# A change to a kernel

A Trainium2 kernel in raw Bass. Each change is traced through the code before it is run; then its result is given, and at the end why.

## The inputs

From the reference program:

~~~python
D_MODEL = 1024
BATCH = 1
SEQ = 256
DEPTH = 2
MLA_HEADS = 8
MLA_NOPE = 64
MLA_ROPE = 32
MLA_V = 64
MLA_QK = MLA_NOPE + MLA_ROPE
MLA_Q_RANK = 256
MLA_KV_RANK = 128
ROPE_THETA = 10000.0
Q_BLOCK = 128
MOBA_HEADS = 8
MOBA_HEAD_DIM = 64
MOBA_W = MOBA_HEADS * MOBA_HEAD_DIM
MOBA_BLOCK = 256
MOBA_TOPK = 3
MOBA_Q_CHUNK = 16
S5_GROUP = 16
S5_GROUPS = D_MODEL // S5_GROUP
S5_STATE = 64
S5_CHUNK = 128
DT_MIN = 1e-3
DT_MAX = 1e-1
D_FF = 4 * D_MODEL
EPS = 1e-6
N_EVEN = (DEPTH + 1) // 2
N_ODD = DEPTH // 2
IN_SIZES = [MLA_Q_RANK, MLA_KV_RANK, MLA_ROPE, MOBA_W, MOBA_W, MOBA_W]
IN_COLS = sum(IN_SIZES)
IN_SPLITS = [int(v) for v in np.cumsum(IN_SIZES)[:-1]]
MIX_WIDTH = MLA_HEADS * MLA_V + MOBA_W
DEPTH_2 = 1
D_MIX = D_MODEL
CONV_CH = D_MIX // 2
CONV_GROUPS = 8
CONV_K = 3
N_HEADS = 8
N_KV_HEADS = 2
HEAD_DIM = 64
ATTN_WIDTH = N_HEADS * HEAD_DIM
KV_WIDTH = N_KV_HEADS * HEAD_DIM
IN_WIDTH = 3 * CONV_CH + ATTN_WIDTH + 2 * KV_WIDTH
WINDOW = 128
BLOCK = 128
def setup_inputs(seed=0):
    out = dict(first_inputs(seed))
    for name, value in second_inputs(seed + 1).items():
        if name != "x":
            out[name + "_2"] = value
    return out
def setup_inputs(seed=0):
    import zlib
    import numpy as np
    out = dict(_drawn_inputs(seed))
    spreads = {}
    factors = {'mix_norm_g': 5.642,
     'g_cq': 8.0,
     'g_ckv': 8.0,
     'g_qn_mla': 8.0,
     'g_kn_mla': 8.0,
     'g_qn_moba': 8.0,
     'g_kn_moba': 8.0,
     'lam_re': 64.0,
     'lam_im': 30.368,
     'log_dt': 34.544,
     'b_re': 40.392,
     'b_im': 41.152,
     'c_re': 42.0,
     'c_im': 40.736,
     'b_ada_2': 3.953,
     'norm1_g_2': 2.674,
     'q_norm_g_2': 8.0,
     'k_norm_g_2': 8.0,
     'sinks_2': 200.0,
     'rel_bias_2': 11.591,
     'conv_out_g_2': 102.439,
     'attn_out_g_2': 100.492,
     'norm2_g_2': 30.16,
     'ffn_norm_g': 4.872,
     'peer_wq_2': 3.788,
     'peer_keys_2': 3.868,
     'peer_u_2': 4.853,
     'peer_v_2': 3.876}
    for name, (base, spread) in spreads.items():
        noise = np.random.default_rng([zlib.crc32(name.encode()), seed]).standard_normal(out[name].shape)
        drawn = base * np.exp(spread * noise) if base else spread * noise
        out[name] = jnp.asarray(drawn.astype(out[name].dtype))
    for name, factor in factors.items():
        out[name] = (out[name] * factor).astype(out[name].dtype)
    return out
~~~

## The kernel

This version passes the check below. Parts that the changes do not touch are left out, as marked.

~~~python
import math
from contextlib import ExitStack
import concourse.bass as bass
from concourse import mybir
import numpy as np
ALU = mybir.AluOpType
ACT = mybir.ActivationFunctionType
AX = mybir.AxisListType
F32 = mybir.dt.float32
F32R = mybir.dt.float32r
U32 = mybir.dt.uint32
I32 = mybir.dt.int32
NEG = -1.0e30
# ... lines 14 to 20 stand in the diff
N_EARLY = 42
ND = 168
LAST_ROWS = 8
LAST_PARTS = 128 // LAST_ROWS
OFF_X = 0
OFF_RING = 32768
OFF_XR = OFF_RING + NRAW * UNIT
OFF_GB = OFF_XR + 2048
OFF_HN = OFF_GB + 2048
OFF_SM = OFF_HN + 2048
def small_layout():
    cols = [("ident", 128), ("mixg", 16), ("lre", 32), ("lim", 32), ("ldt", 32), ("cmask", 128), ("iota", 128), ("bones", 128), ("ones", 1), ("eps", 1),
            ("cos", 32), ("sin", 32), ("iota16", 16), ("starts", 16), ("i32", 32),
            ("ffng", 16), ("n1g", 8), ("n2g", 8), ("gcq", 2), ("gckv", 1),
            ("gqmla", 1), ("gkmla", 1), ("gqmoba", 1), ("gkmoba", 1), ("qng", 1), ("kng", 1),
            ("bada", 32), ("bgate", 8), ("convw", 12), ("convg", 4), ("attng", 4),
            ("sinks", 8)]
    at, out = 0, {}
    for name, n in cols:
        out[name] = (at, n)
        at += n
    return out, at
SML, SMN = small_layout()
SM_FIRST = 240
OFF_ST = OFF_SM + SMN
NST = 480
OFF_SCR = OFF_ST + NST
WORDS = OFF_SCR + 512
def pair_rows():
    at, out = 0, []
    for first, last, width in ((0, 1, 16), (1, 4, 8), (4, 8, 4), (8, 16, 1)):
        out.append((first, last, width, at))
        at += (last - first) * width
    return out, at
PAIR_ROWS, N_PAIRS = pair_rows()
class Signal:
    counted = False
    def __init__(self, sem):
        self.sem, self.n, self.at = sem, 0, {}
    def __call__(self, *event):
        self.n += 1
        if event:
            assert not Signal.counted or self.at[event] == self.n, event
            self.at[event] = self.n
        return self.sem, 1
    def __getitem__(self, event):
        event = event if isinstance(event, tuple) else (event,)
        return self.sem, self.at[event] if Signal.counted else 1
class Bank(Signal):
    def take(self, e, *use):
        if self.n:
            e.wait_ge(self.sem, self.n)
        self(*use)
    def empty(self, e):
        if self.n:
            e.wait_ge(self.sem, self.n)
class StandIn:
    def __getattr__(self, name):
        return self
    def __call__(self, *args, **kwargs):
        return self
def weave(main, side):
    for _ in main:
        next(side, None)
def abreast(*gens):
    gens = list(gens)
    while gens:
        for g in list(gens):
            try:
                next(g)
            except StopIteration:
                gens.remove(g)
        yield
def run(steps):
    for _ in steps:
        pass
def build(nc, T, out):
    with ExitStack() as ctx:
        build_in(ctx, nc, T, out)
def build_in(ctx, nc, T, out):
    ar = ctx.enter_context(nc.sbuf_tensor("arena", [128, WORDS], F32))
    act_hl = ctx.enter_context(nc.sbuf_tensor("act_hi_lo", [128, 4096], F32R))
    hth, htl = act_hl[:, 0:2048], act_hl[:, 2048:4096]
    wh = ctx.enter_context(nc.sbuf_tensor("w_hi", [128, NHL * CUT], F32R))
    wl = ctx.enter_context(nc.sbuf_tensor("w_lo", [128, NHL * CUT], F32R))
    ps = [ctx.enter_context(nc.psum_tensor(f"ps{i}", [128, 512], F32)) for i in range(8)]
    signals = []
    def sem(name):
        return ctx.enter_context(nc.semaphore(name))
    def signal(name, kind=Signal):
# ... lines 111 to 117 stand in the diff
    ssm_in, win_in, out_done = sem("ssm_in"), sem("window_bias_in"), sem("out_done")
    gather_in = [sem(f"gather_in{i}") for i in range(4)]
    ada_in = [sem(f"ada_in{i}") for i in range(4)]
    cond_in, keys_in = sem("cond_in"), sem("keys_in")
    w_used = signal("weights_used")
    turned = signal("turned")
    mm_done = signal("matmul_done")
    u_done = signal("up_units_done")
    bank = [signal(f"bank{i}_empty", Bank) for i in range(8)]
    hi_cut = signal("weights_hi")
    ahi_cut = signal("act_hi_cut")
    squared = signal("squared")
    rooted = signal("rooted")
    copied = signal("copied")
    exped = signal("exped")
    bent = signal("bent")
    tab_a = signal("tables_scalar")
    lo_cut = signal("weights_lo")
    alo_cut = signal("act_lo_cut")
    alo_pool = signal("act_lo_cut_pool")
    stats = signal("stats")
    scaled = signal("scaled")
    shifted = signal("shifted")
    diagonal = signal("diagonal")
    gains = signal("gains")
    roped = signal("roped")
    masked = signal("masked")
    shared = signal("shared")
    x_added = signal("x_added")
    ada_v = signal("ada_vector")
    relu2 = signal("relu_squared")
    tab_v = signal("tables_vector")
    ssm_v = signal("ssm_vector")
    filled = signal("filler_zeros")
    glu_v = signal("glu_vector")
    conv_v = signal("conv_vector")
    pick_v = signal("pick_vector")
    ones_v = signal("one_hots_vector")
    gated = signal("gated")
    rows_v = signal("rows_vector")
    tab_p = signal("tables_pool")
    conv_p = signal("conv_pool")
    win_p = signal("window_pool")
    ones_p = signal("one_hots_pool")
    def V(off, *dims, p0=0, p1=128):
        n = 1
        for d in dims:
            n *= d
        ap = ar[p0:p1, off:off + n]
        if len(dims) == 2:
            ap = ap.rearrange("p (a b) -> p a b", a=dims[0])
        elif len(dims) == 3:
            ap = ap.rearrange("p (a b c) -> p a b c", a=dims[0], b=dims[1])
        return ap
    def sm(name, p1=128):
        o, n = SML[name]
        return ar[0:p1, OFF_SM + o:OFF_SM + o + n]
    def B(ap, shape):
        return ap.to_broadcast(list(shape))
    def pb(i, *dims):
        n = 1
        for d in dims:
            n *= d
        ap = ps[i][:, 0:n]
        if len(dims) == 2:
            ap = ap.rearrange("p (a b) -> p a b", a=dims[0])
        elif len(dims) == 3:
            ap = ap.rearrange("p (a b c) -> p a b c", a=dims[0], b=dims[1])
        return ap
    places = {}
    def stat(name, n):
        if name not in places:
            places[name] = sum(m for _, m in places.values()), n
            assert sum(m for _, m in places.values()) <= NST - 32
        o = OFF_ST + places[name][0]
        return ar[:, o:o + n]
    plan = []
    for j, n in enumerate((512, 512, 512, 416)):
        plan += [(f"w_in{j}", T[f"w_in{j}"][u], 2 * n, 2) for u in range(4)]
    plan += [("w_o", T["w_o"][u], UNIT, 2) for u in range(8)]
    for layer in range(2):
        plan += [(f"ff1_{layer}", T["w_ff1"][layer, u], UNIT, 2) for u in range(32)]
        plan += [(f"ff2_{layer}", T["w_ff2"][layer, u], UNIT, 2) for u in range(32)]
        if layer == 0:
            plan += [("w_glu", T["w_glu"][u], UNIT, 2) for u in range(16)]
    plan += [("w_qkv", T["w_qkv0"][u], UNIT, 2) for u in range(4)]
    plan += [("w_qkv", T["w_qkv1"][u], 512, 2) for u in range(4)]
    plan += [("w_conv", T["w_conv"][u], UNIT, 2) for u in range(12)]
    plan += [("w_out", T["w_out"][u], UNIT, 2) for u in (0, 2, 3, 4, 6, 1, 7, 5)]
    plan += [("peer_wq", T["peer_wq"][u], UNIT, 2) for u in range(16)]
    plan += [("peer_u", T["peer_u"][u], UNIT, 0) for u in range(128)]
    plan += [("peer_v", T["peer_v"][u], UNIT, 2) for u in range(128)]
    chunks = [(i, c) for i, x in enumerate(plan) for c in range(x[3])]
    end = {}
    for n, (i, _) in enumerate(chunks):
        end[plan[i][0]] = n + 1
    last_cut = {i: n for n, (i, _) in enumerate(chunks)}
# ... lines 215 to 231 stand in the diff
    def raw_in(i):
        _, landed, count, _ = raw_place(i)
        return landed, 16 * count
    def raw_piece(n):
        i, c = chunks[n]
        w = plan[i][2] // plan[i][3]
        return raw(i)[:, c * w:(c + 1) * w]
    def cut_places(n):
        i, _ = chunks[n]
        w = plan[i][2] // plan[i][3]
        o = (n % NHL) * CUT
        return wh[:, o:o + w], wl[:, o:o + w]
    POOL_LOWS = (2, 5)
    ident = sm("ident")
    xr = V(OFF_XR, 2, 1024)
    hn = V(OFF_HN, 2, 1024)
    HH = hth[:, :].rearrange("p (a b) -> p a b", a=8)
    HL = htl[:, :].rearrange("p (a b) -> p a b", a=8)
    HQ = [(hth[:, 512 * q:512 * (q + 1)].rearrange("p (m t) -> p m t", m=2),
           htl[:, 512 * q:512 * (q + 1)].rearrange("p (m t) -> p m t", m=2)) for q in range(4)]
    HQB = act_hl[:, :].rearrange("p (h q m t) -> p q m h t", h=2, q=4, m=2)
    got_small, got_rest = (small_in, 16), (rest_in, 16)
    got_rank = (rank_in, 32)
    got_ssm = (ssm_in, 64)
    got_win = (win_in, 32)
    X_BANK = {0: (4, 5, 6, 7), 1: (4, 5, 6, 7), 3: (2, 3, 6, 7)}
    def scale_at(s):
        return V(OFF_HN + 1536 if s == 2 else OFF_SCR, 2, 128)
    def turned_x(s, k):
        return pb(X_BANK[s][k // 2], 2, 2, 128)[:, k % 2]
    def x_gain(s):
        return sm("mixg")[:, 0:8] if s == 0 else sm("ffng")[:, 4 * (s - 1):4 * (s - 1) + 8]
    RANK = 28800
    PROJ, QM, KV, KF, OO = 0, 3904, 5440, 7488, 9024
    QT1, KT1, QT2, KT2, SC = 11072, 13120, 15168, 17216, 19264
    proj = V(PROJ, 2, 1952)
    in_w = (512, 512, 512, 416)
    in_bank = (0, 2, 6, 0)
    cT = V(SC, 3, 256)
    qm = V(QM, 2, 768)
    kv = V(KV, 2, 1024)
    q4 = qm.rearrange("p t (h d) -> p t h d", h=8)
    kf4 = V(KF, 2, 8, 96)
    kr4 = proj[:, :, 384:416].rearrange("p t (a d) -> p t a d", a=1)
    kv4 = kv.rearrange("p t (h d) -> p t h d", h=8)
    qt1, kt1, qt2, kt2 = V(QT1, 8, 256), V(KT1, 8, 256), V(QT2, 8, 256), V(KT2, 8, 256)
    ATT_ST = 24576
    ident_r, mask_r = HH[:, 7, 0:128], HL[:, 7, :].rearrange("p (a b) -> p a b", a=2)
    SQ_MOBA, SQ_K, SQ_Q = (SC + 3072, SC + 3584), SC + 3072, SC + 4608
    def moba_rows(which, t):
        return proj[:, t, 416 + 512 * which:928 + 512 * which]
    less_sinks = stat("less sinks", 8)
    def unit(K, hs, t, qt, kt, d, v, o, bias=None, sink=None, kv_head=None):
        ks = hs if kv_head is None else (kv_head, kv_head)
        return dict(K=K, q=[qt[0:d, h, t * 128:(t + 1) * 128] for h in hs], k=[kt[0:d, h, 0:K] for h in ks],
                    v=v, o=o, bias=bias, sink=sink, less_sink=less_sinks[:, hs[0]:hs[0] + 2])
    units0 = []
    for fam in range(2):
        qt, kt, d = ((qt1, kt1, 96), (qt2, kt2, 64))[fam]
        for hp in range(4):
            for t in range(2):
                hs = (2 * hp, 2 * hp + 1)
                if fam == 0:
                    vv = [[kv4[:, kb, h, 64:128] for kb in range(2)] for h in hs]
                else:
                    vv = [[proj[:, kb, 1440 + 64 * h:1504 + 64 * h] for kb in range(2)] for h in hs]
                units0.append(unit(128 * (t + 1), hs, t, qt, kt, d, vv, [x[:, 4 * fam + hp, t * 128:(t + 1) * 128] for x in (HH, HL)]))
    pj2 = V(4096, 2, 768)
    WB = 16384
    wb = V(WB, 8, 256)
    CV, YC = 0, 14336
    cvT = V(CV, 12, 256)
    yT = V(YC, 4, 256)
    KT3, QT3 = 6144, 7168
    qt3, kt3 = V(QT3, 8, 256), V(KT3, 2, 256)
    oT2 = V(9216, 4, 256)
    units1 = []
    for hp in range(4):
        for t in range(2):
            so = OFF_SM + SML["sinks"][0] + 2 * hp
            kh = hp // 2
            units1.append(unit(128 * (t + 1), (2 * hp, 2 * hp + 1), t, qt3, kt3, 64,
# ... lines 314 to 318 left out
    def groups(gens):
        first, last = {0: 24, 4: 23, 6: 28, 2: 33}, {4: 29, 0: 28, 6: 32, 2: 37}
        made = {c: 0 for c in first}
        for n in range(40):
            for c in first:
                if n >= first[c] and (made[c] < 4 or n >= last[c]):
# ... lines 325 to 343 left out
    def att_steps(att, *stages):
        for step in range(att.n + N_STAGES - 1):
            for k, f in sorted(stages, key=lambda x: -x[0]):
                if 0 <= step - k < att.n:
                    f(step - k)
            yield
    head_banks = {}
    def head_bank(*key):
        if key not in head_banks:
            n = len(head_banks)
            head_banks[key] = 7 if key[0] == "moba" else (2, 3, 4, 5)[n % 4]
        return head_banks[key]
    modT = V(OFF_ST + NST - 32, 4, 8)
    gate_cols = stat("gate columns", 16)
    gb = V(OFF_GB, 1, 1024)
    ADA_PARTS = (2, 5, 0, 1, 3, 4)
    N_ADA = 48
    cond_rows, cond_bent = V(12288, 1024), V(13312, 1024)
    gate_wide = V(13312, 8, 128)
    def ada_slot(n):
        return V(8192 + 1024 * (n % 4), 1024)
    def ada_column(n):
        part, k = ADA_PARTS[n // 8], n % 8
        if n < 16:
            return gate_cols[:, n:n + 1]
        return modT[:, (0, 1, None, 2, 3)[part], k:k + 1]
    def ada_due(step):
        return min(N_ADA, 50 * (step + 1) // 64)
    GATE_WIDE, GATE_SPREAD, GATE_ADDED = {12: 0}, {13: 0}, {15: 0}
    last_gate = gate_cols[:, 8:16]
    SIN, SOUT, SOWN, SROT = 8192, 16384, 24576, 28672
    M_in = V(SIN, 32, 2, 128)
    M_out = V(SOUT, 32, 2, 128)
    M_own = V(SOWN, 32, 128)
    Er, Ei = V(SROT, 32, 64), V(OFF_GB, 32, 64)
    b5, c5 = V(SROT, 2, 32, 16), V(SROT + 1024, 2, 32, 16)
    TA, TB, SK, ST5 = 30720, OFF_SCR, 31232, 31360
    g5 = V(SOWN + 2048, 32, 16)
    masked_b = V(OFF_HN, 32, 2, 32)
    powers = [[V(SOWN + 1024 * w + 512 * ri, 8, 4, 16) for ri in range(2)] for w in range(2)]
    wide_b = V(SOWN + 2048, 8, 2, 128)
    i32, d_rows, g_rows = V(SK, 32), V(SK + 32, 32), V(SK + 64, 32)
    s5t = V(ST5, 44, 32)
    def mask(h, sign=1):
        o = SK + 96 + h + (2 if sign < 0 else 0)
        return ar[:, o:o + 1]
    def trow(k):
        return s5t[:, k, :]
    def prow(k):
        return s5t[:, k:k + 4, :].rearrange("p l q -> p q l")
    (PBR, PBI, PCR, PCI), FR, FI, R4 = (0, 4, 8, 12), 16, 22, 28
    chunk_u = V(0, 32, 64)
    decay = [V(TA, 8, 64), V(TB, 8, 64)]
    ident4 = sm("ident").rearrange("p (c j) -> p j c", j=4)
    def s5_turned(b):
        return [V(2048 + 512 * k, 8, 64) for k in range(4)]
    def s5_states(b):
        return [V(SIN + 2048 * b + 512 * k, 8, 64) for k in range(2)]
    def s5_backed(b):
        return [V(4096 + 2048 * (b % 2) + 512 * k, 8, 64) for k in range(4)]
    def s5_bent(b):
        return V(OFF_HN + 512 * b, 8, 64)
    def s5_turns(b):
        n = OFF_GB - SROT
        o = SROT - 20480 + 512 * b
        return V(20480, 2, n)[:, :, o:o + 512]
    X = V(0, 128, ND)
    hT5 = V(20480, 8, 256)
    QP, SCO = 28672, 24576
    hU = V(SCO, 8, ND)
    row_h = [V(SCO + 2048, 1024), V(SCO + 3072, 1024), V(22528, 1024), V(23552, 1024)]
    row_acc, row_out = row_h, V(0, 8, 256)
    ROW_FIRST = (0, 32, 64, 80, 80 + LAST_ROWS)
    ROW_SUMS = {(24, 0): (0, LAST_ROWS + 16), (48, 0): (1, LAST_ROWS + 48), (60, 0): (2, LAST_ROWS)}
    N_ROWS = ROW_FIRST[4]
    row_g, row_a = [stat(f"rows {n}", N_ROWS) for n in ("gates", "products")]
    row_at = V(OFF_SM + SML["lre"][0], 96)[:, 0:N_ROWS]
    part_rows, part_own, part_sum = sm("cmask"), sm("bones")[:, 0:8], sm("bones")[:, 8:24]
    last_own, last_sum = sm("bones")[:, 24:24 + LAST_PARTS], sm("bones")[:, 24 + LAST_PARTS:24 + LAST_PARTS + LAST_ROWS]
    part_h, last_h, last_rows = V(12288, 8, 128), V(8192, 8, 128), V(9728, 128)
    passes = [("u", p) for p in range(N_ROWS)] + [("v", p) for p in range(N_ROWS)]
    nth = {x: n for n, x in enumerate(passes)}
    N_PASS, N_FIRST, N_BETWEEN, N_LATE, N_ONES = len(passes), 16, 23, 100, 3
    U_COPY = N_EARLY + 4
    def row_group(p):
        return sum(p >= f for f in ROW_FIRST[1:4])
    row_bank = (6, 7, 2, 3, 4, 5, 6, 7)
    def row_slot(g):
        return V(QP + 1024 * (g % 4), 1024)
    def pass_step(n):
        return 1 + 250 * (n - N_LATE) // (N_PASS - N_LATE)
    qp = V(QP, 16, 256)
    scs = V(SCO, 2, 16, 128)
    keys = V(18432, 16, 128)
    def score_bank(t, b):
        return 2 + (2 * b + 1 - t) % 4
    SEL, SEL2 = 13312, 10240
    TVa, TIa, TIf = V(SEL, 16, 16), V(SEL + 256, 16, 16), V(SEL + 512, 16, 16)
    CAND = V(SEL + 768, 8, N_PAIRS)
    EQ = V(SEL + 768, 128, 16)
    EQ4 = V(SEL + 768, 8, 256).rearrange("p h (k i) -> p h k i", k=16)
    TV, TI = V(SEL + 2816, 8, 16), V(SEL + 2944, 8, 16)
    PW, PJ = V(SEL2, 128), V(SEL2 + 128, 128)
    PM, PJf = V(SEL2 + 256, 128), V(SEL2 + 384, 128)
    STEP, PX, PY = V(OFF_HN + 1024, 8, 16), V(OFF_HN + 1152, 128), V(OFF_HN + 1280, 128)
    RIA = [V(SEL2 + 512 + 128 * m, 128) for m in range(3)]
    SUM = V(SEL2 + 896, 8)
    TMP = [V(OFF_HN + 256 * m, 256) for m in range(2)]
    PICK_ROWS, PICK_EXP, PICK_END = 12, {1: 18, 0: 53}, {1: 23, 0: 54}
    iaT, ibT, gT = V(OFF_GB, 256), V(OFF_GB + 256, 256), V(OFF_GB + 512, 256)
    nib, ng = V(OFF_GB + 768, 64, 2), V(OFF_GB + 896, 64, 2)
    iota = sm("iota")
    ONES_AT = (OFF_HN, OFF_HN + 1024, OFF_GB + 1024)
    def one_hots(s):
        o = ONES_AT[s % len(ONES_AT)]
        return V(o, 4, 128), V(o + 512, 4, 128)
    def one_hot_by(s, k):
        if k == 0:
            return "vector"
        return "pool" if k == 1 or k == 2 and s % 2 else "scalar"
    def spread_steps():
        n_left, s, emptied, known, late, due, queue = 4 * (64 - N_EARLY // 2), 0, 0, N_EARLY // 2, None, [], []
        n_spread = ND // 4
        i, row = 0, N_BETWEEN
        for j in range(N_EARLY // 2, 64):
            for n in range(4):
                yield "units", j, n
                if s < n_spread and (i + 1) * n_spread >= (s + 1) * (n_left - 12):
                    if len(due) == 2:
                        yield "spread", due[0]
                        queue.append(due.pop(0))
                    yield "ones", s
                    due.append(s)
                    s += 1
                    if len(queue) > 1:
                        yield "empty", queue.pop(0), 2 * known
                        emptied += 1
                elif s == n_spread and due:
                    yield "spread", due[0]
                    queue.append(due.pop(0))
                elif s == n_spread and queue:
                    yield "empty", queue.pop(0), 2 * known
                    emptied += 1
                if late is not None:
                    yield "late", late, 4 * emptied
                    known += 1
                    late = None
                if n == 3:
                    late = j
                if j == 63 and n == 1:
                    yield "cut",
                if (row - N_BETWEEN) * (n_left - 12) < (i - 3) * (N_LATE - N_BETWEEN) and row < N_LATE:
                    yield "row", row
                    row += 1
                i += 1
                if j == 63 and n == 2:
                    yield "first",
        assert row == N_LATE and emptied == n_spread
        yield "late", late, ND
    def sync_program(e):
        e.dma_start(V(OFF_SM, SM_FIRST), T["small"][:, 0:SM_FIRST]).then_inc(small_in, 16)
        e.wait_ge(x_in[0], 16)
        for i, (_, source, _, _) in enumerate(plan):
            _, landed, _, before = raw_place(i)
            if i == 1:
                e.wait_ge(x_in[1], 16)
            if i == first_v:
                for s in range(ND // 4 - len(ONES_AT), ND // 4):
                    e.wait_ge(*mm_done["spread", s])
            if before is not None and before >= 0 and plan[before][0] == "peer_u":
                e.wait_ge(*u_done["unit", before - first_u])
            elif before is not None and before >= 0:
# ... lines 516 to 519 left out
            elif i == 5:
                e.dma_start(V(RANK, 2, 768), T["w_uq"].rearrange("k p n -> p k n")).then_inc(rank_in, 16)
                e.dma_start(V(RANK + 1536, 1024), T["w_ukv"]).then_inc(rank_in, 16)
    def tensor_program(e):
# ... lines 524 to 533 left out
        def chunk(name):
            n = at["n"]
            at["n"] += 1
            assert plan[chunks[n][0]][0] == name
# ... lines 538 to 600 left out
        def lin_tok(name, n, banks, ready, *use, ks=range(8), order=range(8)):
            for k in ks:
                h, l = chunk(name)
                ready(k)
                if k == order[0]:
                    bank[banks[0]].take(e, *use)
                    bank[banks[1]].take(e, *use)
                for t in range(2):
                    at_t = slice(t * 128, (t + 1) * 128)
                    ins = three(pb(banks[t], n), (HH[:, k, at_t], HL[:, k, at_t]), (h, l), k == order[0], k == order[7])
                ins.then_inc(*w_used())
                yield
        def lin_tok_by_tiles(name, n, banks, ready, *use, order, between):
            yield from lin_tok(name, n, banks, ready, *use, ks=order[:4], order=order)
            yield from between
            pieces = []
            for t in range(2):
                at_t = slice(t * 128, (t + 1) * 128)
                for i, k in enumerate(order[4:]):
                    if t == 0:
                        pieces.append(chunk(name))
# ... lines 622 to 625 left out
                    elif i == 3:
# ... lines 627 to 697 left out
        def attention(name, att, ready):
# ... lines 699 to 711 left out
            def turn(u):
# ... lines 713 to 730 left out
            yield from att_steps(att, (0, scores), (4, turn), (6, values))
# ... lines 732 to 743 left out
        def mix_out(name, ready, banks, side=iter(())):
            for j in range(2):
                if j == 0:
                    weave(lin_tok(name, 512, banks[j], ready, name, j, ks=MIX_ORDER[:6], order=MIX_ORDER), side)
                else:
                    rest = lin_tok(name, 512, banks[0], ready, ks=MIX_ORDER[6:], order=MIX_ORDER)
                    weave(lin_tok_by_tiles(name, 512, banks[j], ready, name, j, order=MIX_ORDER, between=rest), side)
        def down_last(name, j, side):
# ... lines 752 to 754 left out
            def piece(i):
                while len(pieces) <= i:
                    pieces.append(chunk(name))
                return pieces[i]
            for t in range(2):
                at_t = slice(t * 128, (t + 1) * 128)
                for hf in range(2):
                    for m in range(2):
# ... lines 763 to 766 left out
                        elif t == 1 and (hf, m) == (1, 0):
                            w_used()
                            ins.then_inc(w_used()[0], 2)
                        elif t == 1 and (hf, m) == (1, 1):
                            ins.then_inc(*w_used())
                        elif m == 1:
# ... lines 773 to 940 left out
        def window():
# ... lines 942 to 950 left out
            def ready(u):
# ... lines 952 to 954 left out
                elif 4 <= u < 6:
# ... lines 956 to 994 left out
        def pick():
            for t in (1, 0):
                for n in range(PICK_END[t]):
                    if t == 1 and n == PICK_ROWS:
                        rows_of_h()
                    elif t == 1 and n == PICK_ROWS + 6:
# ... lines 1001 to 1007 left out
                if t == 1:
# ... lines 1009 to 1011 left out
                    bank[5].take(e, "last parts")
                    mm(pb(5, 384), last_rows, V(SEL2 + 512, 384), True, True).then_inc(*mm_done("last parts"))
                yield
        def u_unit(j, m):
            u = 2 * j + m
            w = raw(first_u + u).rearrange("p (k n) -> p k n", k=8)
            e.wait_ge(*raw_in(first_u + u))
# ... lines 1019 to 1021 left out
            elif u == U_COPY:
                e.wait_ge(*copied["u input"])
            if u >= U_COPY:
# ... lines 1025 to 1027 left out
            for k in range(8):
                ins = mm(pb(j % 2, 2, ND)[:, m, :], w[:, k, :], src[:, k, 0:ND], k == 0, k == 7)
# ... lines 1030 to 1057 left out
        def row_sum(g, at, k):
            n, o = ROW_FIRST[g + 1] - ROW_FIRST[g], 2 * ND + at
# ... lines 1060 to 1066 left out
        def down_T(name):
            for j in range(63):
                hi, both_parts = HQ[j % 4][0], HQB[:, j % 4]
                for m in range(2):
# ... lines 1071 to 1073 left out
                    for hf in range(2):
# ... lines 1075 to 1077 left out
                        for b in ((0, 2, 3, 1) if first else range(4)):
# ... lines 1079 to 1081 left out
                            mm(pb(k, 2, ND), h[:, cols], both_parts[:, m, :, 0:ND], first, False)
                            ins = mm(pb(k, 2, ND)[:, 0, :], l[:, cols], hi[:, m, 0:ND], False, False)
                        ins.then_inc(*w_used())
            down_T_last(name)
        def down_T_last(name):
# ... lines 1087 to 1089 left out
            def piece(i):
                while len(pieces) <= i:
                    pieces.append(chunk(name))
                return pieces[i]
            for hf in range(2):
                for b in range(4):
                    k, cols = 4 * hf + b, slice(128 * b, 128 * b + 128)
                    for m in range(2):
                        h, l = piece(2 * m + hf)
                        mm(pb(k, 2, ND)[:, 0, :], l[:, cols], hi[:, m, 0:ND], False, False)
                        ins = mm(pb(k, 2, ND), h[:, cols], both_parts[:, m, :, 0:ND], False, m == 1)
# ... lines 1101 to 1173 left out
        for j in range(N_EARLY // 2):
# ... lines 1175 to 1181 left out
        for what, *a in spread_steps():
# ... lines 1183 to 1187 left out
            elif what == "spread":
# ... lines 1189 to 1202 left out
    def vector_program(e):
        at = dict(n=0, cut=0, last=end["peer_wq"] - 1)
# ... lines 1205 to 1213 left out
        def cut_ahead():
            while at["cut"] <= min(at["n"] + AHEAD, at["last"]):
# ... lines 1216 to 1406 left out
        def add_to_x(bk, t, j, event, gate=None):
# ... lines 1408 to 1411 left out
            tmp = V(OFF_HN + 1024 * t, 512)
# ... lines 1413 to 1459 left out
        def ada_end():
# ... lines 1461 to 1463 left out
            tt(last_gate, last_gate, sm("bgate"), ALU.add).then_inc(*ada_v("last gate"))
# ... lines 1465 to 1521 left out
        def s5_tables():
# ... lines 1523 to 1568 left out
            e.tensor_copy(Ei[:, :, 1:2], trow(FI).unsqueeze(2)).then_inc(*tab_v("turn", 0))
            yield
            def double(k):
                n = 2 ** k
                lo, up = slice(0, n), slice(n, 2 * n)
                tm = Er[:, :, 2 * n:3 * n] if n < 32 else V(OFF_HN, 32, 32)
                fr, fi = [B(trow(f + k).unsqueeze(2), [128, 32, n]) for f in (FR, FI)]
                e.wait_ge(*tab_v["turn", k - 1])
# ... lines 1577 to 1589 left out
                tt(Ei[:, :, up], Ei[:, :, up], tm, ALU.add).then_inc(*tab_v("turn", k))
# ... lines 1591 to 1612 left out
        def s5():
            def turn(b):
# ... lines 1615 to 1617 left out
                if b == 0:
                    e.wait_ge(*tab_v["turn", 5])
# ... lines 1620 to 1651 left out
            for b in range(4):
                turn(b)
# ... lines 1654 to 1660 left out
        def glu():
            first = end["w_glu"] - 32
            for j in range(2):
# ... lines 1664 to 1666 left out
                def gated(j=j):
                    for t in range(2):
                        s = V(OFF_HN + 1024 * t, 512)
# ... lines 1670 to 1677 left out
                for k, _ in enumerate(lin_tok(gated)):
# ... lines 1679 to 1683 left out
                    elif j == 1 and k == 6:
# ... lines 1685 to 1760 left out
        def pick(t):
# ... lines 1762 to 1772 left out
            for first, last, n, o in PAIR_ROWS:
                m = last - first
                ins = tt(CAND[:, :, o:o + m * n].rearrange("p h (a b) -> p h a b", a=m),
                         B(va[:, :, 0, first:last].unsqueeze(3), [128, 8, m, n]),
# ... lines 1777 to 1838 left out
            itv = V(OFF_GB, 3, 256)[:, :, t * 128:(t + 1) * 128]
# ... lines 1840 to 1867 left out
        def row_indices():
# ... lines 1869 to 1874 left out
            s, last = slice(64, 80), slice(80, N_ROWS)
            own, three = V(OFF_HN + 512, 3, 8, 16), V(OFF_HN + 896, 3, 16)
# ... lines 1877 to 1882 left out
            e.wait_ge(*mm_done["last parts"])
# ... lines 1884 to 1890 left out
            e.wait_ge(*bank[5]["last parts"])
            e.tensor_reduce(three2, own2.rearrange("p m a b -> p m b a"), AX.X, ALU.add).then_inc(*pick_v("last parts"))
# ... lines 1893 to 1895 left out
            e.wait_ge(*pick_v["last parts"])
            stt(row_a[:, last], three2[:, 1, :], 128.0, three2[:, 0, :], ALU.mult, ALU.add)
            e.tensor_copy(row_g[:, last], three2[:, 2, :]).then_inc(*pick_v("row_numbers"))
            e.wait_ge(*pick_v["row_numbers"])
            e.tensor_copy(row_at.bitcast(U32), row_a).then_inc(*pick_v("rows"))
        def row_pass(n):
# ... lines 1902 to 1917 left out
            elif p in ROW_FIRST:
# ... lines 1919 to 1931 left out
        for ks, last in (((0,), 0), ((1,), 1), ((2, 3), 2), ((4, 5), 3)):
            low_x(0, ks)
            at["last"] = last
            cut_ahead()
        at["last"] = end["peer_wq"] - 1
        low_x(0, (6, 7))
        for k, _ in enumerate(lin_tok()):
            if k == 4:
                mean_square(0)
            elif k == 5:
# ... lines 1942 to 1945 left out
            elif k == 6:
# ... lines 1947 to 2025 left out
        for what, *a in spread_steps():
            if what == "ones" and a[0] >= N_ONES:
                one_hot(*a)
            elif what == "row":
                row_pass(*a)
            elif what == "cut":
                at["last"] = end["peer_wq"] + 1
                cut_ahead()
            elif what == "first":
                cut_pair("peer_v", 0, X[:, 0:2, :])
            elif what == "empty":
                empty_gates(*a)
            elif what == "late" and a[1]:
                u_late(*a)
        at["last"] = len(chunks) - 1
        down("peer_v", 128, lambda j: X[:, 2 * j:2 * j + 2, :], side=row_passes())
        for k in range(8):
            e.wait_ge(*copied["row_out", k])
            stt(row_out[:, k, 0:ND], pb(k, 2, ND)[:, 0, :], last_gate[:, k:k + 1], row_out[:, k, 0:ND], ALU.mult,
# ... lines 2045 to 2051 left out
    def scalar_program(e):
        at = dict(n=0, cut=0, last=end["peer_wq"] - 1)
# ... lines 2054 to 2060 left out
        def cut_ahead():
            while at["cut"] <= min(at["n"] + AHEAD, at["last"]):
# ... lines 2063 to 2185 left out
        def scale_heads(src, n, d, sq_at, event, before=None):
# ... lines 2187 to 2307 left out
        def ffn(layer, x_ready, side=iter(())):
# ... lines 2309 to 2321 left out
            for j in range(16):
# ... lines 2323 to 2334 left out
                elif j == 4:
                    x_ready(1)
                    square(s, 1, V(7168, 1024)).then_inc(*squared("norm", s))
                elif j == 12:
# ... lines 2339 to 2452 left out
        def glu():
            for j in range(2):
                def gates(j=j):
                    e.wait_ge(w_used.sem, end["w_glu"] - 16 + 8 * j)
                    for t in range(2):
# ... lines 2458 to 2460 left out
                        act(V(OFF_HN + 1024 * t, 512), pb(bk, 512), ACT.Sigmoid).then_inc(bank[bk].sem, 1)
# ... lines 2462 to 2464 left out
                for k, _ in enumerate(lin_tok(gates if j == 0 else None)):
# ... lines 2466 to 2468 left out
                    elif j == 1 and k == 5:
                        cut_x(3, (0, 1))
                    elif j == 1 and k == 6:
# ... lines 2472 to 2519 left out
        def pick():
            R3 = RIA[2].rearrange("p (h k) -> p h k", h=8)
            for t in (1, 0):
                for n in range(PICK_EXP[t]):
                    if t == 1 and n == PICK_ROWS - 2:
                        copy(part_h.rearrange("p k (a b) -> p k a b", a=8),
                             B(hT5[:, :, 176:192].unsqueeze(2), [128, 8, 8, 16]))
                        copy(last_rows.rearrange("p (a b) -> p a b", a=LAST_PARTS),
                             B(ident[:, ND - 128:48].unsqueeze(1), [128, LAST_PARTS, LAST_ROWS]))
                        copy(last_h.rearrange("p k (a b) -> p k a b", a=LAST_PARTS),
                             B(hT5[:, :, ND:176].unsqueeze(2),
# ... lines 2531 to 2568 left out
        def u_early(j):
            e.wait_ge(*u_done["unit", 2 * j + 1])
            act(X[:, 2 * j:2 * j + 2, :], pb(j % 2, 2, ND), ACT.Gelu_apprx_tanh).then_inc(bank[j % 2].sem, 1)
        scratch = dict(used=None)
        def u_late(j, to):
            bk = j % 2
            e.wait_ge(*u_done["unit", 2 * j + 1])
            if to < ND:
                ins = act(X[:, 2 * j:2 * j + 2, to:ND], pb(bk, 2, ND)[:, :, to:ND], ACT.Gelu_apprx_tanh)
            if to > 0:
                if scratch["used"] is not None:
                    e.wait_ge(*gated["u", scratch["used"]])
                scratch["used"] = j
                ins = act(V(OFF_SCR, 2, 256)[:, :, 0:to], pb(bk, 2, ND)[:, :, 0:to], ACT.Gelu_apprx_tanh)
# ... lines 2583 to 2595 left out
        for k, last in ((0, 1), (2, 2), (4, 3)):
            cut_x(0, (k, k + 1))
            at["last"] = last
            cut_ahead()
        at["last"] = end["peer_wq"] - 1
        cut_x(0, (6, 7))
        for k, _ in enumerate(in_block(0)):
            if k == 2:
                squares(0, lambda t: e.wait_ge(x_in[t], 16), [hn[:, 0], hn[:, 1]])
            elif k == 4:
# ... lines 2606 to 2632 left out
        e.wait_ge(*tab_v["turn", 5])
        rows_roots(2, OFF_HN, "ff2_0")
# ... lines 2635 to 2675 left out
        for j in range(N_EARLY // 2):
# ... lines 2677 to 2681 left out
        for h in range(2):
            ins = copy(hU[:, 4 * h:4 * h + 4, :], hT5[:, 4 * h:4 * h + 4, 0:ND])
# ... lines 2684 to 2686 left out
        def ready(j):
            if j == 0:
                e.wait_ge(*gated["spread", ND // 4 - 1])
            elif j == 1:
                e.wait_ge(*gated["u", 63])
        for what, *a in spread_steps():
            if what == "units":
                copy_rest(waiting)
            elif what == "row" and a[0] in after_products:
                row_gelu(after_products[a[0]])
            elif what == "cut":
                at["last"] = end["peer_wq"] + 1
                cut_ahead()
            elif what == "first":
                copy_rest(waiting)
                cut_pair("peer_v", 0, X[:, 0:2, :], ready)
            elif what == "ones":
                one_hot(*a)
            elif what == "empty":
                waiting.append(a)
            elif what == "late":
                copy_rest(waiting)
                u_late(*a)
        at["last"] = len(chunks) - 1
        down("peer_v", 128, lambda j: X[:, 2 * j:2 * j + 2, :], ready)
        for k in range(8):
            e.wait_ge(*mm_done["down bank", k])
            act(row_out[:, k, 0:ND], pb(k, 2, ND)[:, 1, :], ACT.Copy,
                scale=last_gate[:, k:k + 1])
            act(row_out[:, k, ND:256], ps[k][:, 2 * ND:2 * ND + N_ROWS], ACT.Copy,
# ... lines 2717 to 2723 left out
    def gpsimd_program(e):
# ... lines 2725 to 2849 left out
        e.dma_start(V(OFF_GB, 1024), T["gb"]).then_inc(gate_bias_in, 16)
# ... lines 2851 to 2900 left out
        for what, *a in spread_steps():
            if what == "ones" and a[0] >= N_ONES:
                one_hot(*a)
            elif what == "row":
# ... lines 2905 to 2947 left out
def _arrays(a):
# ... lines 2949 to 2962 left out
    sml["starts"] = np.broadcast_to(np.array([o + n * i for first, last, n, o in PAIR_ROWS for i in range(last - first)], f), (128, 16))
# ... lines 2964 to 3011 left out
    order = [w[:, off + 128 * k:off + 128 * k + 128] for k in range(4) for off in (512, 1024, 0)]
    r["w_conv"] = _units_T(np.concatenate(order, 1))
# ... lines 3014 to 3047 left out
~~~

## The check

Each version is built for the chip and then run in the instruction-level simulator with its race detector on. The run must end, and the outputs must be finite and agree with the reference within bounds. A version can fail by a data race, a semaphore race, a deadlock, NaN or inf, wrong values, a read of memory that it has not written, or a refusal by the build. The simulator fills memory that was never written with NaN and refuses most reads of bytes that still belong to an earlier tile. The race detector takes semaphore waits and drains, with what follows from them, as order. Queue order serves between TensorE's matmuls and transposes, except in the row-tile case below; on another engine it does not order a compute instruction's write after an earlier compute instruction's read, whatever the distance. It also counts as data races, when nothing orders them, two engines on one PSUM bank and 32-partition quadrant, reads included; two matmuls from different row tiles of one tiling mode into one bank and quadrant; and two Pool instructions in which different Q7 cores both read or both write the same 16 partitions, the cores being counted from each operand's start partition. A wait on an engine's compute instruction covers its earlier compute instructions. Most reads of SBUF or PSUM bytes last written under another tensor's name are refused, padding included.

## Change 1, to the kernel above

~~~diff
--- before.py
+++ after.py
@@ -14,7 +14,8 @@
 EPS = 1e-6
 UNIT = 1024
 NRAW = 4
-NDEEP = 8
+NDEEP = 5
+N_EXTRA = 96
 CUT = 512
 NHL = 4
 AHEAD = 3
@@ -111,7 +112,7 @@
         signals.append(kind(sem(name)))
         return signals[-1]
     ring_in = [sem(f"ring_in{i}") for i in range(NRAW)]
-    deep_in = [sem(f"deep_in{i}") for i in range(NDEEP - NRAW)]
+    deep_in = [sem(f"deep_in{i}") for i in range(NDEEP)]
     x_in = [sem(f"x_in{t}") for t in range(2)]
     small_in, rest_in, rank_in, gate_bias_in = sem("small_in"), sem("rest_in"), sem("rank_in"), sem("gate_bias_in")
     parts_in = sem("parts_in")
@@ -215,17 +216,26 @@
     len_of = {name: sum(plan[i][0] == name for i, _ in chunks) for name in end}
     first_u = next(i for i, x in enumerate(plan) if x[0] == "peer_u")
     first_v = next(i for i, x in enumerate(plan) if x[0] == "peer_v")
-    DEEP = (128 * ND, OFF_GB + 1024, OFF_HN, OFF_HN + 1024)
+    DEEP = (128 * ND - 1024, 128 * ND, OFF_GB + 1024, OFF_HN, OFF_HN + 1024)
+    slots = ([(OFF_RING + k * UNIT, ring_in[k]) for k in range(NRAW)]
+              + [(DEEP[k], deep_in[k]) for k in range(NDEEP)])
+    def units_in_slots():
+        order, used, last = list(range(NRAW)), [0] * len(slots), [None] * len(slots)
+        for i in range(len(plan)):
+            if i == first_u:
+                order = [NRAW, NRAW + 1] + order
+            elif i == first_u + N_EXTRA:
+                order.remove(NRAW)
+            elif i == first_v:
+                order = list(range(NRAW + 2, NRAW + NDEEP)) + order
+            k = order.pop(0)
+            order.append(k)
+            used[k] += 1
+            yield slots[k][0], slots[k][1], used[k], last[k]
+            last[k] = i
+    raw_places = list(units_in_slots())
     def raw_place(i):
-        m = i - first_v
-        turn, k = divmod(m, NDEEP)
-        if m < 0:
-            return OFF_RING + (i % NRAW) * UNIT, ring_in[i % NRAW], i // NRAW + 1, i - NRAW
-        if k < NDEEP - NRAW:
-            return DEEP[k], deep_in[k], turn + 1, i - NDEEP if turn else None
-        r = (first_v + k) % NRAW
-        loaded = (first_v - 1 - r) // NRAW + 1
-        return OFF_RING + r * UNIT, ring_in[r], loaded + turn + 1, i - NDEEP if turn else first_v - NRAW + k % NRAW
+        return raw_places[i]
     def raw(i):
         o = raw_place(i)[0]
         return ar[:, o:o + plan[i][2]]
~~~

### Trace

1. The hunks, in order.
 - Constants: `NDEEP` goes from 8 (a total) to 5 (an extra count), and `N_EXTRA = 96` is new.
 - Semaphores: `deep_in` goes from 4 semaphores to 5.
 - Placement: `DEEP` gains a first address, `128 * ND - 1024`. `slots` lists 4 ring slots and 5 deep ones. `units_in_slots` hands out slots in rotation. `raw_place` becomes a table lookup that returns address, semaphore, use count and previous occupant.

2. Addresses. ND is 168, so `128 * ND` = 21504. The deep slots are therefore:
 - slot 4: words 20480 to 21504
 - slot 5: words 21504 to 22528
 - slot 6: `OFF_GB + 1024`
 - slot 7: `OFF_HN`
 - slot 8: `OFF_HN + 1024`

 A unit is 1024 words and the arena is unchanged, so no space is added. One more semaphore is a small growth.

3. The rotation, run by hand. Before `first_u` the order is the ring 0, 1, 2, 3, so unit i takes slot i % 4 with use count i // 4 + 1 and previous occupant i - 4 (None for the first four). This equals the old formula, except that the old one gave negative values, and `before is not None and before >= 0` treats both alike.
 - At `i == first_u`, `order = [NRAW, NRAW + 1] + order`. u0 takes slot 4, u1 takes slot 5, u2 to u5 take the ring slots.
 - u6 takes slot 4 again with `before` = u0, and u7 takes slot 5 with `before` = u1.
 - At u96 (96 = 16 × 6) the head of the order is slot 4. `order.remove(4)` drops it, so u96 takes slot 5, whose previous occupant is u91.
 - At `first_v`, slots 6, 7, 8 go first, then the remaining five (5 and the ring). Eight slots rotate from there.

4. Semaphore values. `raw_in` waits for `16 * count` on the slot's own semaphore. Each reuse waits on the previous occupant before the DMA is issued: `e.wait_ge(*u_done["unit", before - first_u])` for peer_u occupants. One load per semaphore is in flight, so a wait for 16 × count can only be met by that load. The Trainium skill asks for one semaphore per in-flight slot, and this keeps to that. No semaphore race here.

5. Does slot 4 collide with X? `X = V(0, 128, ND)` ends at 21504, so words 20480 to 21504 are part of row 121 and rows 122 to 127. Row 121 spans 20328 to 20496. `u_late` writes those rows for j = 60 (rows 120, 121) and later, that is after units 120 and 121. The last loads of slot 4 are u90 and earlier, and unit 90 precedes unit 121 on TensorE, whose completion `u_late` waits on through `u_done["unit", 2 * j + 1]`. Against the writes behind `u_late` this collision is closed by the `N_EXTRA` removal.

6. Slots 6 to 8 at the start of peer_v. Sync still runs `if i == first_v:` with the waits on `mm_done["spread", s]` for the last three one-hot sets before it issues the first of them. The three addresses are those of `ONES_AT`, so the old protection covers them. Slot 5 is no longer first-used there but carries a peer_u occupant and waits on its `u_done`. These close.

7. What else lives in words 20480 to 22528 when u0 is loaded? `hT5 = V(20480, 8, 256)` is exactly 20480 to 22528. Slot 4 is `hT5[:, 0:4, :]` and slot 5 is `hT5[:, 4:8, :]`. In the earlier code the first deep slot, 21504, was touched only from `first_v` on; the new code touches both from `first_u` on.

8. Is hT5 still live then? In the scalar program, after `for j in range(N_EARLY // 2)`, comes `copy(hU[:, 4 * h:4 * h + 4, :], hT5[:, 4 * h:4 * h + 4, 0:ND])`. TensorE waits for that copy only at `elif u == U_COPY: e.wait_ge(*copied["u input"])`, with `U_COPY` = 42 + 4 = 46. The assignment of `src` is left out. The names and the wait, with `src[:, k, 0:ND]` in the matmul, leave hT5 as the source for u0 to u45. hU begins at SCO = 24576, the bytes of `scs`, which supports a late copy. The scalar `pick` also reads `hT5[:, :, 176:192]` and `hT5[:, :, ND:176]`.

9. Does any wait hold the first load back? For u0 and u1 `last[k]` is None, so neither `if before is not None ...` branch runs. Preceding waits on the same queue concern earlier units (peer_wq occupants) and not hT5. Lines 516 to 519 are left out, but the diff does not change them. No hold could help in any case: TensorE must have u0 landed, `e.wait_ge(*raw_in(first_u + u))`, before multiplying it with hT5, and both need the same words. The landed u0 has destroyed `hT5[:, 0:4]`, and u1 destroys `hT5[:, 4:8]`. The values of all units up to the copy, and of hU afterwards, are wrong whatever the schedule.

10. Is there also an unordered pair? u6 goes to slot 4 after sync passes `u_done["unit", 0]`. Unit 1 on TensorE then reads `src[:, 0..3, 0:ND]`, words from 20480, while the DMA for u6 writes 20480 to 21504. The wait covers unit 0 and its predecessors only, not unit 1. TensorE waits for u6's landing only at unit 6, so units 1 to 5 read those words with no order against the write. The same holds for u7 in slot 5: its wait on `u_done["unit", 1]` leaves units 2 to 6 reading hT5's upper half. Sync cannot be held off by u2 to u5, since their ring slots wait only on peer_wq users that precede u0. So this pair is unordered by the printed waits, and it recurs for u12, u13 and onward up to unit 45.

11. Other pairs. The scalar copies of `hT5[:, :, 176:192]` in `pick` may also be unordered with u0's load. How `pick` is woven with `u_early` is left out, so no claim rests on it. The hU copy against the loads of later units in slot 4 is another pair of the same kind: the printed lines show no sync wait on `copied["u input"]`.

12. Weighing. Wrong values from the overwritten hT5 are certain, but they are judged when outputs are compared at the end. The u6 load against unit 1's reads is met during the run by the race detector. Deadlock has no basis, since waits point only to earlier units. The data are finite weights, so NaN is not implied. The forecast is a data race on words 20480 to 22528 between the peer_u loads and the readers of hT5, with wrong values behind it.

Verdict before the run: it fails with a data race (chance of passing: 4 in 100).

### Result

The version failed with a data race.

~~~text
RaceCondition: Single-core race (core 0)
READ(arena) without proper synchronization with prior op WRITE(arena) that updates deep_in1 to 16, but this READ only waited on deep_in1 >= 0. The prior op is SDMA packets on HWDGE queue of SP (qSPDynamicHW) engines 0,1,2,3,4,5,6,7,8,9,10,11,12,13,14,15 (#217 on engine 0).
Prior Instruction I-479 :  SP DMACopy out=[dt.float32@arena_set+21504:[[44863, 128], [1, 1024]]] in=[dt.float32@in_peer_u_set+131072:[[1024, 128], [1, 1024]]] queue=qSPDynamicHW mode=Copy oob_is_err=True cce_op=AluOpType.bypass single_packet=False ant_dge_precooked=True  update:S[deep_in1]+=16
Current Instruction I-15908 :  PE Matmult out=[dt.float32@ps0_set:[[512, 128], [1, 168]]] in=[dt.float32@arena_set+21504:[[44863, 128], [1, 168]], dt.float32@arena_set+20992:[[44863, 128], [1, 128]]] start_tensor_calc=False stop_tensor_calc=False tile_size=(128, 128) tile_position=(0, 0) 
~~~

## Trying a fix

Steps 7 to 9: SP's u1 load (`deep_in1`, 21504) hits PE's read of `hT5[:, 4, 0:168]`; weights at 20992 are u0, k = 4. Slot 5 must await unit 46. Slot 4 has no window: first "empty" comes at unit 49, when `copy_rest` likely fills X rows above 20480.

~~~diff
--- before.py
+++ after.py
@@ -15,6 +15,5 @@
 UNIT = 1024
 NRAW = 4
-NDEEP = 5
-N_EXTRA = 96
+NDEEP = 4
 CUT = 512
 NHL = 4
@@ -217,5 +216,7 @@
     first_u = next(i for i, x in enumerate(plan) if x[0] == "peer_u")
     first_v = next(i for i, x in enumerate(plan) if x[0] == "peer_v")
-    DEEP = (128 * ND - 1024, 128 * ND, OFF_GB + 1024, OFF_HN, OFF_HN + 1024)
+    U_COPY = N_EARLY + 4
+    first_extra = first_u + U_COPY + NRAW
+    DEEP = (128 * ND, OFF_GB + 1024, OFF_HN, OFF_HN + 1024)
     slots = ([(OFF_RING + k * UNIT, ring_in[k]) for k in range(NRAW)]
               + [(DEEP[k], deep_in[k]) for k in range(NDEEP)])
@@ -223,10 +224,8 @@
         order, used, last = list(range(NRAW)), [0] * len(slots), [None] * len(slots)
         for i in range(len(plan)):
-            if i == first_u:
-                order = [NRAW, NRAW + 1] + order
-            elif i == first_u + N_EXTRA:
-                order.remove(NRAW)
+            if i == first_extra:
+                order = [NRAW] + order
             elif i == first_v:
-                order = list(range(NRAW + 2, NRAW + NDEEP)) + order
+                order = list(range(NRAW + 1, NRAW + NDEEP)) + order
             k = order.pop(0)
             order.append(k)
@@ -435,5 +434,4 @@
     nth = {x: n for n, x in enumerate(passes)}
     N_PASS, N_FIRST, N_BETWEEN, N_LATE, N_ONES = len(passes), 16, 23, 100, 3
-    U_COPY = N_EARLY + 4
     def row_group(p):
         return sum(p >= f for f in ROW_FIRST[1:4])
@@ -518,4 +516,6 @@
             if i == 1:
                 e.wait_ge(x_in[1], 16)
+            if i == first_extra:
+                e.wait_ge(*u_done["unit", U_COPY])
             if i == first_v:
                 for s in range(ND // 4 - len(ONES_AT), ND // 4):
~~~

The extra slot at 21504 joins the rotation at u50, after `u_done["unit", 46]`, which follows PE's reads of hT5 and, through `copied["u input"]`, the Scalar copies. All units up to 46 are loaded earlier, so no wait is circular. Five slots serve peer_u and eight serve peer_v, and the semaphore total returns to the old one. `U_COPY` moves up because the table is built before its old line. The risk is a left-out reader or user of 21504 to 22528 late in peer_u. Chance of passing: 85 in 100.

The patched version passed the check.

The run confirms that waiting for unit 46 orders the slot at 21504; the patched version was not run on a chip. The patch cures the fault. It gives up the extra slots for u0 to u49 and the whole of slot 4. Dropping slot 4 was not tested alone and rests partly on the left-out `copy_rest`; an address outside hT5 and X would be another place to mend.

## Why change 1 failed

The rule is in the code and the message: a read and a load of the same bytes must be ordered, and here each load must come after the last read of the hT5 words that it overwrites. Before the change, peer_u units used only the ring, and 21504 was loaded first in the peer_v phase. At k = 0 to 3 unit 0 reads words that u0 has overwritten, ordered by its wait on u0 and so not flagged. A chip is harmed: u0 must land before unit 0 runs, over hT5.

The trace in hindsight. Steps 7 to 9 decided it. Step 12 is false in "The u6 load against unit 1's reads is met during the run": the message shows the u1 load against unit 0 at k = 4, an earlier pair that step 10 missed. The u6 and u7 pairs were not reached.

That hT5 is the input of the first units rested on a left-out `src` line; the message's input address settles it for unit 0. The scalar reads of step 11 stay unsettled for the failing version. Whether step 5's account of X is complete also stays unsettled: it counts only the writes behind `u_late`, and no run tested slot 4 after unit 46. The patched version loads nothing over hT5 before unit 46 is done, so it has neither the lost input nor the u6 and u7 pairs.

To carry over. When a ring of load slots is extended or used earlier, list every tensor whose words each new slot covers, and check that the first load into it is ordered after the last read and write of what those words held before, and that any later write of them by another user is ordered after the reads of the last unit loaded there. A slot with no previous occupant gets no wait from the `before` branches; where nothing else orders its first load after the earlier uses of the words, a wait has to be written for it, as the `if i == first_v:` block does.
